# A change to a kernel

A Trainium2 kernel in Tile for eight cores. Each change is traced through the code before it is run; then its result is given, and at the end why.

## The inputs

From the reference program:

~~~python
D_MODEL = 1024
BATCH = 1
SEQ = 512
DEPTH = 1
RET_HEADS = 4
RET_HEAD_DIM = 128
RET_WIDTH = RET_HEADS * RET_HEAD_DIM
RET_CHUNK = 128
RET_ROPE_BASE = 10000.0
ATT_HEADS = 8
ATT_HEAD_DIM = 64
ATT_WIDTH = ATT_HEADS * ATT_HEAD_DIM
ATT_ROT_DIM = ATT_HEAD_DIM // 4
ATT_ROPE_BASE = 500000.0
MOBA_BLOCK = 256
MOBA_TOPK = 3
QUERY_BLOCK = 128
MIX_WIDTH = RET_WIDTH + ATT_WIDTH
IN_WIDTH = 4 * RET_WIDTH + 3 * ATT_WIDTH
FFN_DIM = 2816
NORM_EPS = 1e-6
kernel_name = "hybrid_retention_moba_macaron"
_drawn_inputs = setup_float32
def setup_float32(seed: int = 0) -> dict:
    key = jax.random.key(0)
    ks = jax.random.split(key, 16)
    L = DEPTH
    def w(k, shape, fan_in):
        return jax.random.normal(k, shape, jnp.float32) * fan_in ** -0.5
    def gain(k, shape):
        return 1.0 + 0.02 * jax.random.normal(k, shape, jnp.float32)
    return {
        "x": jax.random.normal(ks[0], (BATCH, SEQ, D_MODEL), jnp.float32),
        "ffn1_norm_w": gain(ks[1], (L, D_MODEL)),
        "ffn1_w_gate": w(ks[2], (L, D_MODEL, FFN_DIM), D_MODEL),
        "ffn1_w_up": w(ks[3], (L, D_MODEL, FFN_DIM), D_MODEL),
        "ffn1_w_down": w(ks[4], (L, FFN_DIM, D_MODEL), FFN_DIM),
        "mix_norm_w": gain(ks[5], (L, D_MODEL)),
        "w_in": w(ks[6], (L, D_MODEL, IN_WIDTH), D_MODEL),
        "ret_out_beta": gain(ks[7], (L, RET_WIDTH)),
        "q_norm_w": gain(ks[8], (L, ATT_HEAD_DIM)),
        "k_norm_w": gain(ks[9], (L, ATT_HEAD_DIM)),
        "att_out_beta": gain(ks[10], (L, ATT_WIDTH)),
        "w_out": w(ks[11], (L, MIX_WIDTH, D_MODEL), MIX_WIDTH),
        "ffn2_norm_w": gain(ks[12], (L, D_MODEL)),
        "ffn2_w_gate": w(ks[13], (L, D_MODEL, FFN_DIM), D_MODEL),
        "ffn2_w_up": w(ks[14], (L, D_MODEL, FFN_DIM), D_MODEL),
        "ffn2_w_down": w(ks[15], (L, FFN_DIM, D_MODEL), FFN_DIM),
    }
def setup_float32(seed=0):
    import zlib
    import numpy as np
    out = dict(_drawn_inputs(seed))
    spreads = {}
    factors = {'ffn1_norm_w': 4.677,
     'ret_out_beta': 8.0,
     'q_norm_w': 5.873,
     'k_norm_w': 5.07,
     'att_out_beta': 4.955,
     'ffn2_norm_w': 8.0}
    for name, (base, spread) in spreads.items():
        noise = np.random.default_rng([zlib.crc32(name.encode()), seed]).standard_normal(out[name].shape)
        drawn = base * np.exp(spread * noise) if base else spread * noise
        out[name] = __import__('jax').numpy.asarray(drawn.astype(out[name].dtype))
    for name, factor in factors.items():
        out[name] = (out[name] * factor).astype(out[name].dtype)
    return out
def setup_inputs():
    return {k: jnp.asarray(v).astype(jnp.bfloat16) for k, v in setup_float32(0).items()}
~~~

## The kernel

This version passes the check below. Lines that stand in the diff are not repeated here, as marked.

~~~python
import numpy as np
import ml_dtypes
import concourse.bass as bass
from concourse import mybir
# ... lines 5 to 19 stand in the diff
        "ffn1_w_up": (None, None, C8),
        "ffn1_w_down": (None, C8, None),
        "ffn2_w_gate": (None, None, C8),
        "ffn2_w_up": (None, None, C8),
        "ffn2_w_down": (None, C8, None),
        "ret_out_beta": (None, C8),
        "att_out_beta": (None, C8),
    }
def _consts():
    bf = ml_dtypes.bfloat16
    p = np.arange(128)
    ident = np.eye(128, dtype=np.float32)
    sel = (p[:, None] % 16 == np.arange(16)[None, :]).astype(np.float32)
    ones = np.full((128, 128), 1.0 / 1024, np.float32)
    cmask = np.where(p[None, :] <= p[:, None], 0.0, NEG).astype(np.float32)
    cb = np.concatenate([ident, sel, ones, cmask], axis=1).astype(bf)
    tok = np.arange(512, dtype=np.float64)
    inv = 10000.0 ** (-np.arange(64, dtype=np.float64) * 2.0 / 128)
    ang = tok[:, None] * inv[None, :]
    rt = np.concatenate([np.cos(ang), np.sin(ang)], axis=1)
    inv2 = 500000.0 ** (-np.arange(8, dtype=np.float64) * 2.0 / 16)
    ang2 = tok[:, None] * inv2[None, :]
    at = np.concatenate([np.cos(ang2), np.sin(ang2)], axis=1)
    tab = np.concatenate([rt, at], axis=1).astype(np.float32)
    tab = tab.reshape(4, 128, 144).transpose(1, 0, 2).copy()
    dec = np.zeros((4, 128, 512), np.float64)
    for h in range(4):
# ... lines 47 to 53 stand in the diff
    x = ins["x"][0]
    out = outs[0][0]
    cb_np, tab_np, dec_np, id_np = _consts()
    cb_d = nc.inline_tensor(cb_np, name="cbt")
    tab_d = nc.inline_tensor(tab_np, name="tabt")
    dec_d = nc.inline_tensor(dec_np, name="dect")
    id_d = nc.inline_tensor(id_np, name="idt")
    with (
        tc.sbuf_pool(name="one", bufs=1) as one,
        tc.sbuf_pool(name="wk", bufs=2) as wk,
        tc.psum_pool(name="ps", bufs=8) as psp,
# ... lines 65 to 109 stand in the diff
            (256, 64, pid * 64 + 2048), (320, 64, pid * 64 + 2560),
            (384, 64, pid * 64 + 1024), (448, 64, (hd * 4 + 1 - pid) * 64 + 1024),
            (512, 64, pid * 64 + 1536), (576, 64, pid * 64 + 3072),
# ... lines 113 to 149 stand in the diff
                inc = cc.remote_dma_broadcast_einops(dst, src, remote_sem=sm, rearrange="R (S p) f -> S (R p) f")
                cc.wait_inc(sm, inc, acquire=[dst])
            def ag(dst, src, pat):
# ... lines 153 to 238 stand in the diff
            akT = one.tile([64, 512], FP, name="akT")
            vv = one.tile([128, 4, 128], FP, name="vv")
            av = one.tile([128, 4, 64], FP, name="av")
# ... lines 242 to 280 stand in the diff
                V.tensor_tensor(out=rot[:], in0=p1[:, 0:256].rearrange("p (k d) -> p k d", k=4), in1=cos4, op=ALU.mult)
                u = wk.tile([128, 2, 2, 64], F32, name="u")
                sin2 = tab[:, T, 64:128].unsqueeze(1).to_broadcast([128, 2, 64])
# ... lines 284 to 311 stand in the diff
                P.matmul(pa[:, 0:n], aqT[:, c], akT[:, 0:n], start=True, stop=False)
                P.matmul(pa[:, T * 128:n], ident, cmask, start=False, stop=True)
                pr = psum()
                for J in range(T + 1):
# ... lines 316 to 376 stand in the diff
                    P.matmul(ps[0:16, :], sel, rcv[2][T][:, k * 512:(k + 1) * 512], start=True, stop=True)
                    V.scalar_tensor_tensor(out=f_[:, k * 512:(k + 1) * 512], in0=ps[0:16, :], scalar=32.0,
# ... lines 379 to 410 stand in the diff
~~~

## The check

Each version is built for the chip and then run in the instruction-level simulator with its race detector on. The run must end, and the outputs must be finite and agree with the reference within bounds. A version can fail by a data race, a semaphore race, a deadlock, NaN or inf, wrong values, a read of memory that it has not written, or a refusal by the build. The simulator fills memory that was never written with NaN and refuses most reads of bytes that still belong to an earlier tile. Tile gives a tile its slot at its first write; tiles of one tag take their slots in the order in which the code first writes them, while other ready work may be reordered; a deadlock over slots is found when the kernel is built.

## Change 1, to the kernel above

~~~diff
--- before.py
+++ after.py
@@ -5,15 +5,14 @@
 BF = mybir.dt.bfloat16
 FP = mybir.dt.float16
 F32 = mybir.dt.float32
-I32 = mybir.dt.int32
 ACT = mybir.ActivationFunctionType
 ALU = mybir.AluOpType
 AX = mybir.AxisListType
+ET = mybir.EngineType
 C8 = ("core_a", "core_b", "hbm")
 GROUPS = [list(range(8))]
 EPS = 1e-6
 NEG = -1e30
-FS = [(0, 128), (128, 128), (256, 96)]
 def input_shard_spec():
     return {
         "ffn1_w_gate": (None, None, C8),
@@ -47,7 +46,34 @@
         lg = np.log(1.0 - 2.0 ** (-5.0 - h))
         diff = np.arange(512)[None, :] - p[:, None]
         dec[h] = np.where(diff >= 0, np.exp(np.maximum(diff, 0) * lg), 0.0) * 128 ** -0.5
-    return cb, tab.reshape(128, 576), dec.astype(bf), ident
+    return cb, tab.reshape(128, 576), dec.astype(np.float32), ident
+class Plan:
+    def __init__(self):
+        self.u = {}
+    def add(self, name, emit, dur, deps=(), at=0.0):
+        self.u[name] = dict(emit=emit, dur=dur, deps=list(deps), at=at)
+    def order(self):
+        succ = {n: [] for n in self.u}
+        for n, d in self.u.items():
+            for m, lat in d["deps"]:
+                succ[m].append((n, lat))
+        tail = {}
+        for n in reversed(list(self.u)):
+            tail[n] = self.u[n]["dur"] + max([lat + tail[m] for m, lat in succ[n]], default=0.0)
+        done, t, left, seq = {}, 0.0, list(self.u), []
+        while left:
+            ready = {}
+            for n in left:
+                if all(m in done for m, _ in self.u[n]["deps"]):
+                    ready[n] = max([self.u[n]["at"]] + [done[m] + lat for m, lat in self.u[n]["deps"]])
+            first = min(ready.values())
+            t = max(t, first)
+            n = max((k for k in ready if ready[k] <= t + 0.1), key=lambda k: tail[k])
+            t = max(t, ready[n]) + self.u[n]["dur"]
+            done[n] = t
+            left.remove(n)
+            seq.append(n)
+        return seq, t
 def kernel(tc, ins, outs):
     nc = tc.nc
     V, S, P, G = nc.vector, nc.scalar, nc.tensor, nc.gpsimd
@@ -65,45 +91,52 @@
     ):
         def psum():
             return psp.tile([128, 512], F32, name="bank")
-        def psum_bf(dt=FP):
+        def psum_h(dt=FP):
             return psp.tile([128, 1024], dt, name="bankb", tag="bank")
+        xt = [one.tile([128, 1024], BF, name=f"xt{t}") for t in range(4)]
+        cb = one.tile([128, 400], BF, name="cb")
+        ident, sel, ones, cmask = cb[:, 0:128], cb[:, 128:144], cb[:, 144:272], cb[:, 272:400]
+        w1 = [one.tile([128, 8, 384], BF, name=f"w1_{i}") for i in range(2)] + [one.tile([128, 3, 1024], BF, name="w1_2")]
+        w2 = [one.tile([128, 8, 384], BF, name=f"w2_{i}") for i in range(2)] + [one.tile([128, 3, 1024], BF, name="w2_2")]
+        vec = one.tile([25, 128], BF, name="vec")
+        eps = one.tile([128, 1], F32, name="eps")
+        xown = one.tile([64, 1024], BF, name="xown")
+        win = one.tile([128, 8, 640], BF, name="win")
+        tab = one.tile([128, 4, 144], F32, name="tab")
+        dec = one.tile([128, 512], F32, name="dec")
+        qkw = one.tile([128, 2, 64], BF, name="qkw")
+        idf = one.tile([128, 128], F32, name="idf")
+        wo = one.tile([128, 1024], BF, name="wo")
+        V.memset(eps[:], EPS)
+        for w in (w1, w2):
+            for i in range(2):
+                G.memset(w[i][:, :, 352:384], 0.0)
+            G.memset(w[2][96:128, 2, :], 0.0)
+        def load_gu(w, src):
+            r = src[0].rearrange("(t p) f -> p t f", p=128)
+            return [nc.sync.dma_start(out=w[:, q * 4:q * 4 + 4, 0:352], in_=r[:, q * 4:q * 4 + 4, :]) for q in range(2)]
+        def load_d(w, src):
+            return [nc.sync.dma_start(out=w[:, 0:2, :], in_=src[0][0:256, :].rearrange("(t p) f -> p t f", p=128)),
+                    nc.sync.dma_start(out=w[0:96, 2, :], in_=src[0][256:352, :])]
+        def load_x(t):
+            nc.sync.dma_start(out=xt[t][:], in_=x[t * 128:(t + 1) * 128, :])
+        load_x(0)
+        nc.sync.dma_start(out=cb[:], in_=cb_d[:, :])
+        nc.scalar.dma_start(out=vec[0:8, :], in_=ins["ffn1_norm_w"][0].rearrange("(a b) -> a b", b=128))
+        nc.scalar.dma_start(out=vec[8:16, :], in_=ins["mix_norm_w"][0].rearrange("(a b) -> a b", b=128))
+        nc.scalar.dma_start(out=vec[16:24, :], in_=ins["ffn2_norm_w"][0].rearrange("(a b) -> a b", b=128))
+        nc.scalar.dma_start(out=vec[24:25, 0:64], in_=ins["ret_out_beta"][:, :])
+        nc.scalar.dma_start(out=vec[24:25, 64:128], in_=ins["att_out_beta"][:, :])
+        load_gu(w1[0], ins["ffn1_w_gate"])
+        load_x(1)
+        load_gu(w1[1], ins["ffn1_w_up"])
+        load_x(2)
+        load_d(w1[2], ins["ffn1_w_down"])
+        load_x(3)
         pid = nc.sync.partition_id()
         hd = pid // 2
-        cb = one.tile([128, 400], BF, name="cb")
-        nc.sync.dma_start(out=cb[:], in_=cb_d[:, :])
-        ident, sel, ones, cmask = cb[:, 0:128], cb[:, 128:144], cb[:, 144:272], cb[:, 272:400]
-        identh = one.tile([128, 128], FP, name="identh")
-        V.tensor_copy(identh[:], ident)
-        xt = [one.tile([128, 1024], BF, name=f"xt{t}") for t in range(4)]
-        for t in range(2):
-            nc.sync.dma_start(out=xt[t][:], in_=x[t * 128:(t + 1) * 128, :])
-        vec = one.tile([25, 128], BF, name="vec")
-        for i, k in enumerate(["ffn1_norm_w", "mix_norm_w", "ffn2_norm_w"]):
-            nc.scalar.dma_start(out=vec[i * 8:(i + 1) * 8, :], in_=ins[k][0].rearrange("(a b) -> a b", b=128))
-        nc.scalar.dma_start(out=vec[24:25, 0:64], in_=ins["ret_out_beta"][:, :])
-        nc.scalar.dma_start(out=vec[24:25, 64:128], in_=ins["att_out_beta"][:, :])
-        wg1 = one.tile([128, 8, 352], BF, name="wg1")
-        wu1 = one.tile([128, 8, 352], BF, name="wu1")
-        wg2 = one.tile([128, 8, 352], BF, name="wg2")
-        wu2 = one.tile([128, 8, 352], BF, name="wu2")
-        wd1 = one.tile([128, 3, 1024], BF, name="wd1")
-        wd2 = one.tile([128, 3, 1024], BF, name="wd2")
-        def load_gu(w, src):
-            r = src[0].rearrange("(t p) f -> p t f", p=128)
-            for q in range(2):
-                nc.sync.dma_start(out=w[:, q * 4:q * 4 + 4, :], in_=r[:, q * 4:q * 4 + 4, :])
-        def load_d(w, src):
-            nc.sync.dma_start(out=w[:, 0:2, :], in_=src[0][0:256, :].rearrange("(t p) f -> p t f", p=128))
-            nc.sync.dma_start(out=w[0:96, 2, :], in_=src[0][256:352, :])
-        load_gu(wg1, ins["ffn1_w_gate"])
-        load_gu(wu1, ins["ffn1_w_up"])
-        for t in range(2, 4):
-            nc.sync.dma_start(out=xt[t][:], in_=x[t * 128:(t + 1) * 128, :])
-        load_d(wd1, ins["ffn1_w_down"])
-        xown = one.tile([64, 1024], BF, name="xown")
         for t in range(4):
             nc.sync.dma_start(out=xown[t * 16:(t + 1) * 16, :], in_=x[bass.ds(pid * 16 + t * 128, 16), :])
-        win = one.tile([128, 8, 640], BF, name="win")
         w_in = ins["w_in"][0].rearrange("(t p) f -> p t f", p=128)
         cols = [
             (0, 128, hd * 128), (128, 128, hd * 128 + 512),
@@ -113,37 +146,26 @@
         ]
         for o, n, src in cols:
             nc.sync.dma_start(out=win[:, :, o:o + n], in_=w_in[:, :, bass.ds(src, n)])
-        tab = one.tile([128, 4, 144], F32, name="tab")
         nc.sync.dma_start(out=tab[:].rearrange("p a b -> p (a b)"), in_=tab_d[:, :])
-        dec = one.tile([128, 512], BF, name="dec")
         nc.sync.dma_start(out=dec[:], in_=dec_d[bass.ds(hd, 1), :, :].rearrange("a p f -> (a p) f"))
-        qkw = one.tile([128, 2, 64], BF, name="qkw")
         nc.sync.dma_start(out=qkw[:, 0, :], in_=ins["q_norm_w"][:, :].partition_broadcast(128).rearrange("p a b -> p (a b)"))
         nc.sync.dma_start(out=qkw[:, 1, :], in_=ins["k_norm_w"][:, :].partition_broadcast(128).rearrange("p a b -> p (a b)"))
-        idf = one.tile([128, 128], F32, name="idf")
         nc.sync.dma_start(out=idf[:], in_=id_d[:, :])
-        wo = one.tile([128, 1024], BF, name="wo")
         w_out = ins["w_out"][0]
         nc.sync.dma_start(out=wo[0:64, :], in_=w_out[bass.ds(pid * 64, 64), :])
         nc.sync.dma_start(out=wo[64:128, :], in_=w_out[bass.ds(pid * 64 + 512, 64), :])
-        load_gu(wg2, ins["ffn2_w_gate"])
-        load_gu(wu2, ins["ffn2_w_up"])
-        load_d(wd2, ins["ffn2_w_down"])
+        late = load_gu(w2[0], ins["ffn2_w_gate"]) + load_gu(w2[1], ins["ffn2_w_up"]) + load_d(w2[2], ins["ffn2_w_down"])
+        def after(dma, inst):
+            tc.add_manual_dep(dma.ins, inst.ins.name, mybir.DependencyInfo(mybir.DependencyClass.Sync, mybir.DependencyReason.DATA),
+                              reason="later weights stay behind the first exchanges")
         rcv = [[one.tile([128, 1024], FP, name=f"rcv{s}_{t}") for t in range(4)] for s in range(3)]
-        agb = [[one.tile([128, 8, 256], FP, name=f"agb{s}_{h}") for h in range(2)] for s in range(2)]
+        agb = [[one.tile([128, 8, 128], FP, name=f"agb{s}_{t}") for t in range(4)] for s in range(2)]
         fin = [one.tile([128, 1024], BF, name=f"fin{t}") for t in range(4)]
         shared = [r[:] for s in rcv for r in s] + [a[:] for s in agb for a in s] + [f[:] for f in fin]
-        def rsqrt(v, shape, tg):
-            y = wk.tile(shape, F32, name="rs_y" + tg)
-            t_ = wk.tile(shape, F32, name="rs_t" + tg)
-            V.tensor_scalar(out=y[:].bitcast(I32), in0=v.bitcast(I32), scalar1=-0.5, scalar2=float(0x5F3759DF),
-                            op0=ALU.mult, op1=ALU.add)
-            for _ in range(3):
-                V.tensor_tensor(out=t_[:], in0=y[:], in1=y[:], op=ALU.mult)
-                V.scalar_tensor_tensor(out=t_[:], in0=t_[:], scalar=-0.5, in1=v, op0=ALU.mult, op1=ALU.mult)
-                V.scalar_tensor_tensor(out=y[:], in0=t_[:], scalar=1.5, in1=y[:], op0=ALU.add, op1=ALU.mult)
-            return y
-        with tc.collective(replica_groups=GROUPS, shared_outs=shared, sems=20) as cc:
+        with (
+            tc.collective(replica_groups=GROUPS, shared_outs=shared, sems=24) as cc,
+            tc.manual_schedule(engines={ET.PE, ET.DVE, ET.Activation, ET.Pool}),
+        ):
             sems = list(cc.sems)
             def a2a(dst, src):
                 sm = sems.pop()
@@ -153,86 +175,102 @@
                 sm = sems.pop()
                 inc = cc.remote_dma_broadcast_einops(dst, src, remote_sem=sm, repeat=pat)
                 cc.wait_inc(sm, inc, acquire=[dst])
+            def rsqrt(out_, v, scale, tg):
+                l_ = wk.tile([128, v.shape[1]], F32, name="ln" + tg)
+                S.activation(out=l_[:], in_=v, func=ACT.Ln, scale=scale, bias=eps[:])
+                S.activation(out=out_, in_=l_[:], func=ACT.Exp, scale=-0.5)
+            plan = Plan()
+            identh = one.tile([128, 128], FP, name="identh")
             wv = one.tile([128, 25], F32, name="wv")
-            pv = psum_bf(BF)
-            P.transpose(pv[:, 0:25], vec[:], ident[0:25, 0:25])
-            V.tensor_copy(wv[:], pv[:, 0:25])
-            xnT = [one.tile([128, 8, 256], FP, name=f"xnT{h}") for h in range(2)]
-            def prep(t):
+            wh = one.tile([128, 1], F32, name="wh")
+            xnT = [one.tile([128, 8, 128], FP, name=f"xnT{h}") for h in range(4)]
+            def u_wv():
+                pv = psum_h(BF)
+                P.transpose(pv[:, 0:25], vec[:], ident[0:25, 0:25])
+                V.tensor_copy(wv[:], pv[:, 0:25])
+                V.tensor_copy(identh[:], ident)
+            def u_prep(t):
                 junk = wk.tile([128, 1024], BF, name="junk")
                 v = wk.tile([128, 1], F32, name="v0")
                 S.activation(out=junk[:], in_=xt[t][:], func=ACT.Square, accum_out=v[:])
-                V.tensor_scalar(out=v[:], in0=v[:], scalar1=1.0 / 1024, scalar2=EPS, op0=ALU.mult, op1=ALU.add)
-                r = rsqrt(v[:], [128, 1], "1")
-                xn = wk.tile([128, 1024], FP, name="xn")
-                V.tensor_scalar(out=xn[:], in0=xt[t][:], scalar1=r[:], scalar2=None, op0=ALU.mult)
-                pt = psum_bf()
-                for dt in range(8):
-                    P.transpose(pt[:, dt * 128:(dt + 1) * 128], xn[:, dt * 128:(dt + 1) * 128], identh[:])
-                V.tensor_tensor(out=xnT[t // 2][:, :, (t % 2) * 128:(t % 2) * 128 + 128],
-                                in0=pt[:].rearrange("p (a b) -> p a b", a=8),
-                                in1=wv[:, 0:8].unsqueeze(2).to_broadcast([128, 8, 128]), op=ALU.mult)
-            xoT = [one.tile([128, 8, 32], F32, name=f"xoT{h}") for h in range(2)]
-            def prep_own():
-                pt = psum_bf(BF)
+                r = wk.tile([128, 1], F32, name="r0")
+                rsqrt(r[:], v[:], 1.0 / 1024, "0")
+                dg = wk.tile([128, 128], FP, name="dg")
+                V.tensor_scalar(out=dg[:], in0=ident, scalar1=r[:], scalar2=None, op0=ALU.mult)
+                for k in range(2):
+                    pt = psum()
+                    for d in range(4):
+                        dt = k * 4 + d
+                        P.matmul(pt[:, d * 128:(d + 1) * 128], xt[t][:, dt * 128:(dt + 1) * 128], dg[:], start=True, stop=True)
+                    V.tensor_tensor(out=xnT[t][:, k * 4:k * 4 + 4, :], in0=pt[:].rearrange("p (a b) -> p a b", a=4),
+                                    in1=wv[:, k * 4:k * 4 + 4].unsqueeze(2).to_broadcast([128, 4, 128]), op=ALU.mult)
+            xoT = one.tile([128, 8, 64], F32, name="xoT")
+            def u_own():
+                pt = psum_h(BF)
                 for dt in range(8):
                     P.transpose(pt[:, dt * 64:(dt + 1) * 64], xown[:, dt * 128:(dt + 1) * 128], ident[0:64, 0:64])
-                for h in range(2):
-                    V.tensor_copy(xoT[h][:], pt[:, 0:512].rearrange("p (a b) -> p a b", a=8)[:, :, h * 32:h * 32 + 32])
-            def ffn_half(s, h, rhs, wg, wu, wd):
-                hT = wk.tile([128, 3, 256], FP, name="hT")
-                for f, (fo, fs) in enumerate(FS):
-                    ps = psum()
+                S.copy(xoT[:].rearrange("p a b -> p (a b)"), pt[:, 0:512])
+            st = {}
+            def u_gate(s, T, rhs, w):
+                pg = psum()
+                for f in range(3):
                     for dt in range(8):
-                        P.matmul(ps[0:fs, 0:256], wg[:, dt, fo:fo + fs], rhs(dt), start=dt == 0, stop=dt == 7)
+                        P.matmul(pg[:, f * 128:(f + 1) * 128], w[0][:, dt, f * 128:(f + 1) * 128], rhs(dt), start=dt == 0, stop=dt == 7)
+                e = wk.tile([128, 384], F32, name="e")
+                S.activation(out=e[:], in_=pg[:, 0:384], func=ACT.Exp, scale=-1.0)
+                V.tensor_scalar(out=e[:], in0=e[:], scalar1=1.0, scalar2=None, op0=ALU.add)
+                V.reciprocal(e[:], e[:])
+                st[s, T] = pg, e
+            def u_up(s, T, rhs, w):
+                pg, e = st[s, T]
+                pu = psum()
+                for f in range(3):
                     for dt in range(8):
-                        P.matmul(ps[0:fs, 256:512], wu[:, dt, fo:fo + fs], rhs(dt), start=dt == 0, stop=dt == 7)
-                    sg = wk.tile([128, 256], F32, name="sg")
-                    S.activation(out=sg[0:fs, :], in_=ps[0:fs, 0:256], func=ACT.Silu)
-                    V.scalar_tensor_tensor(out=hT[0:fs, f, :], in0=ps[0:fs, 256:512], scalar=1.0 / 64, in1=sg[0:fs, :],
-                                           op0=ALU.mult, op1=ALU.mult)
-                for t in range(2):
-                    y = wk.tile([128, 1024], FP, name="y")
-                    for n in range(2):
-                        ps = psum()
-                        for f, (fo, fs) in enumerate(FS):
-                            P.matmul(ps[:], hT[0:fs, f, t * 128:(t + 1) * 128], wd[0:fs, f, n * 512:(n + 1) * 512],
-                                     start=f == 0, stop=f == 2)
-                        if n == 0:
-                            S.copy(y[:, 0:512], ps[:])
-                        else:
-                            V.tensor_copy(y[:, 512:1024], ps[:])
-                    a2a(rcv[s][h * 2 + t][:], y[:])
-            def reduce_half(s, h, res, scale, wcol):
+                        P.matmul(pu[:, f * 128:(f + 1) * 128], w[1][:, dt, f * 128:(f + 1) * 128], rhs(dt), start=dt == 0, stop=dt == 7)
+                V.scalar_tensor_tensor(out=e[:], in0=pg[:, 0:384], scalar=1.0 / 64, in1=e[:], op0=ALU.mult, op1=ALU.mult)
+                hT = wk.tile([128, 384], FP, name="hT")
+                V.tensor_tensor(out=hT[:], in0=pu[:, 0:384], in1=e[:], op=ALU.mult)
+                st[s, T] = hT
+            def u_down(s, T, n, w):
+                hT = st[s, T]
+                if n == 0:
+                    st["y", s, T] = wk.tile([128, 1024], FP, name="y")
+                y = st["y", s, T]
                 ps = psum()
-                p3 = ps[:, 0:256].rearrange("p (a b) -> p a b", a=8)
-                for t in range(2):
-                    for dt in range(8):
-                        P.matmul(p3[:, dt, t * 16:(t + 1) * 16], rcv[s][h * 2 + t][:, dt * 128:(dt + 1) * 128], sel,
-                                 start=True, stop=True)
-                x1 = one.tile([128, 8, 32], F32, name=f"xr{s}_{h}")
-                V.scalar_tensor_tensor(out=x1[:], in0=p3, scalar=scale, in1=res, op0=ALU.mult, op1=ALU.add)
-                sq = wk.tile([128, 8, 32], BF, name="sq")
+                for f in range(3):
+                    P.matmul(ps[:], hT[:, f * 128:(f + 1) * 128], w[2][:, f, n * 512:(n + 1) * 512], start=f == 0, stop=f == 2)
+                evac(y, ps, n)
+                if n == 1:
+                    a2a(rcv[s][T][:], y[:])
+            def evac(y, ps, n):
+                if n == 0:
+                    S.copy(y[:, 0:512], ps[:])
+                else:
+                    V.tensor_copy(y[:, 512:1024], ps[:])
+            def u_sum(s, T, res, scale, wcol):
+                ps = psum()
+                p3 = ps[:, 0:128].rearrange("p (a b) -> p a b", a=8)
+                for dt in range(8):
+                    P.matmul(p3[:, dt, :], rcv[s][T][:, dt * 128:(dt + 1) * 128], sel, start=True, stop=True)
+                x1 = one.tile([128, 8, 16], F32, name=f"xr{s}_{T}")
+                i = V.scalar_tensor_tensor(out=x1[:], in0=p3, scalar=scale, in1=res(), op0=ALU.mult, op1=ALU.add)
+                sq = wk.tile([128, 8, 16], BF, name="sq")
                 S.activation(out=sq[:], in_=x1[:], func=ACT.Square)
-                xw = wk.tile([128, 8, 32], F32, name="xw")
-                G.tensor_tensor(out=xw[:], in0=x1[:], in1=wv[:, wcol:wcol + 8].unsqueeze(2).to_broadcast([128, 8, 32]), op=ALU.mult)
+                xw = wk.tile([128, 8, 16], F32, name="xw")
+                V.tensor_tensor(out=xw[:], in0=x1[:], in1=wv[:, wcol:wcol + 8].unsqueeze(2).to_broadcast([128, 8, 16]), op=ALU.mult)
+                st["x", s, T] = x1, sq, xw
+                return i
+            def u_norm(s, T):
+                x1, sq, xw = st["x", s, T]
                 pm = psum()
                 for dt in range(8):
-                    P.matmul(pm[:, 0:32], ones, sq[:, dt, :], start=dt == 0, stop=dt == 7)
-                v = wk.tile([128, 32], F32, name="v32")
-                V.tensor_scalar(out=v[:], in0=pm[:, 0:32], scalar1=EPS, scalar2=None, op0=ALU.add)
-                r = rsqrt(v[:], [128, 32], "32")
-                hn = wk.tile([128, 256], FP, name="hn")
-                if s == 0:
-                    for t in range(2):
-                        V.tensor_tensor(out=hn[:].rearrange("p (k d t) -> p d t k", k=16, d=8)[:, :, t, :],
-                                        in0=xw[:, :, t * 16:t * 16 + 16],
-                                        in1=r[:, t * 16:t * 16 + 16].unsqueeze(1).to_broadcast([128, 8, 16]), op=ALU.mult)
-                else:
-                    V.tensor_tensor(out=hn[:].rearrange("p (d c) -> p d c", d=8), in0=xw[:],
-                                    in1=r[:].unsqueeze(1).to_broadcast([128, 8, 32]), op=ALU.mult)
-                ag(agb[s][h][:], hn[:], "R p c -> S p R c")
-                return x1
+                    P.matmul(pm[:, 0:16], ones, sq[:, dt, :], start=dt == 0, stop=dt == 7)
+                r = wk.tile([128, 16], F32, name="r16")
+                rsqrt(r[:], pm[:, 0:16], 1.0, "16")
+                hn = wk.tile([128, 128], FP, name="hn")
+                pat = "p (k d) -> p d k" if s == 0 else "p (d k) -> p d k"
+                V.tensor_tensor(out=hn[:].rearrange(pat, d=8), in0=xw[:], in1=r[:].unsqueeze(1).to_broadcast([128, 8, 16]), op=ALU.mult)
+                ag(agb[s][T][:], hn[:], "R p c -> S p R c")
             qT = one.tile([128, 512], FP, name="qT")
             kT = one.tile([128, 512], FP, name="kT")
             aqT = one.tile([64, 512], FP, name="aqT")
@@ -242,39 +280,37 @@
             gs = one.tile([128, 4, 64], F32, name="gs")
             aC = one.tile([128, 4, 2, 64], F32, name="aC")
             aS = one.tile([128, 4, 2, 16], F32, name="aS")
-            def rope_tables():
-                w_ = qkw[:].unsqueeze(1).to_broadcast([128, 4, 2, 64])
-                G.tensor_copy(aC[:], w_)
+            def u_tables():
+                V.tensor_scalar(out=qkw[:, 0, :], in0=qkw[:, 0, :], scalar1=0.125, scalar2=None, op0=ALU.mult)
+                G.tensor_copy(aC[:], qkw[:].unsqueeze(1).to_broadcast([128, 4, 2, 64]))
                 for k in range(2):
                     c_ = tab[:, :, 128:136]
                     s_ = tab[:, :, 136:144]
-                    w1 = qkw[:, k, 0:8].unsqueeze(1).to_broadcast([128, 4, 8])
-                    w2 = qkw[:, k, 8:16].unsqueeze(1).to_broadcast([128, 4, 8])
-                    G.tensor_tensor(out=aC[:, :, k, 0:8], in0=c_, in1=w1, op=ALU.mult)
-                    G.tensor_tensor(out=aC[:, :, k, 8:16], in0=c_, in1=w2, op=ALU.mult)
-                    G.tensor_tensor(out=aS[:, :, k, 0:8], in0=s_, in1=w2, op=ALU.mult)
+                    wa = qkw[:, k, 0:8].unsqueeze(1).to_broadcast([128, 4, 8])
+                    wb = qkw[:, k, 8:16].unsqueeze(1).to_broadcast([128, 4, 8])
+                    G.tensor_tensor(out=aC[:, :, k, 0:8], in0=c_, in1=wa, op=ALU.mult)
+                    G.tensor_tensor(out=aC[:, :, k, 8:16], in0=c_, in1=wb, op=ALU.mult)
+                    G.tensor_tensor(out=aS[:, :, k, 0:8], in0=s_, in1=wb, op=ALU.mult)
                     G.tensor_scalar(out=aS[:, :, k, 0:8], in0=aS[:, :, k, 0:8], scalar1=-1.0, scalar2=None, op0=ALU.mult)
-                    G.tensor_tensor(out=aS[:, :, k, 8:16], in0=s_, in1=w1, op=ALU.mult)
-            def proj(T):
-                h, t = T // 2, T % 2
-                a5 = agb[0][h][:].rearrange("p r (k d t) -> p (r k) d t", k=16, d=8)
-                p1, p2 = psum(), psum()
-                for dt in range(8):
-                    l_ = a5[:, :, dt, t]
-                    P.matmul(p1[:], l_, win[:, dt, 0:512], start=dt == 0, stop=dt == 7)
-                    P.matmul(p2[:, 0:128], l_, win[:, dt, 512:640], start=dt == 0, stop=dt == 7)
-                S.copy(vv[:, T, :], p1[:, 384:512])
-                th = wk.tile([128, 64], F32, name="th")
-                S.activation(out=th[:], in_=p2[:, 0:64], func=ACT.Tanh, scale=0.5)
-                S.copy(av[:, T, :], p2[:, 64:128])
-                V.scalar_tensor_tensor(out=gs[:, T, :], in0=th[:], scalar=1.0, in1=p2[:, 0:64], op0=ALU.add, op1=ALU.mult)
+                    G.tensor_tensor(out=aS[:, :, k, 8:16], in0=s_, in1=wa, op=ALU.mult)
+            def u_proj(T, q):
+                a4 = agb[0][T][:].rearrange("p r (k d) -> p (r k) d", k=16)
+                if q == 0:
+                    st["p", T] = psum(), psum()
+                p1, p2 = st["p", T]
+                for dt in (2 * q, 2 * q + 1):
+                    P.matmul(p1[:], a4[:, :, dt], win[:, dt, 0:512], start=dt == 0, stop=dt == 7)
+                    i = P.matmul(p2[:, 0:128], a4[:, :, dt], win[:, dt, 512:640], start=dt == 0, stop=dt == 7)
+                return i
+            def u_post(T):
+                p1, p2 = st["p", T]
                 aqk = p1[:, 256:384].rearrange("p (k d) -> p k d", k=2)
                 v = wk.tile([128, 2], F32, name="v2")
-                jk = wk.tile([128, 64], FP, name="jk")
+                jk = wk.tile([128, 64], BF, name="jk")
                 for k in range(2):
                     S.activation(out=jk[:], in_=aqk[:, k, :], func=ACT.Square, accum_out=v[:, k:k + 1])
-                V.tensor_scalar(out=v[:], in0=v[:], scalar1=1.0 / 64, scalar2=EPS, op0=ALU.mult, op1=ALU.add)
-                r = rsqrt(v[:], [128, 2], "2")
+                r = wk.tile([128, 2], F32, name="r2")
+                rsqrt(r[:], v[:], 1.0 / 64, "2")
                 rot = wk.tile([128, 4, 64], F32, name="rot")
                 rk4 = p1[:, 0:256].rearrange("p (k h d) -> p k h d", k=2, h=2)
                 cos4 = tab[:, T, 0:64].unsqueeze(1).to_broadcast([128, 4, 64])
@@ -284,28 +320,39 @@
                 V.scalar_tensor_tensor(out=u[:, :, 0, :], in0=rk4[:, :, 1, :], scalar=-1.0, in1=sin2, op0=ALU.mult, op1=ALU.mult)
                 V.tensor_tensor(out=u[:, :, 1, :], in0=rk4[:, :, 0, :], in1=sin2, op=ALU.mult)
                 qk = wk.tile([128, 384], FP, name="qk")
-                G.tensor_tensor(out=qk[:, 0:256], in0=rot[:].rearrange("p a b -> p (a b)"),
-                                in1=u[:].rearrange("p a b c -> p (a b c)"), op=ALU.add)
+                qa = qk[:, 256:384].rearrange("p (k d) -> p k d", k=2)
                 xn = wk.tile([128, 2, 64], F32, name="xna")
                 V.tensor_tensor(out=xn[:], in0=aqk, in1=r[:].unsqueeze(2).to_broadcast([128, 2, 64]), op=ALU.mult)
+                V.tensor_tensor(out=qk[:, 0:256], in0=rot[:].rearrange("p a b -> p (a b)"),
+                                in1=u[:].rearrange("p a b c -> p (a b c)"), op=ALU.add)
                 ua = wk.tile([128, 2, 16], F32, name="ua")
-                G.tensor_tensor(out=ua[:, :, 0:8], in0=xn[:, :, 8:16], in1=aS[:, T, :, 0:8], op=ALU.mult)
-                G.tensor_tensor(out=ua[:, :, 8:16], in0=xn[:, :, 0:8], in1=aS[:, T, :, 8:16], op=ALU.mult)
-                qa = qk[:, 256:384].rearrange("p (k d) -> p k d", k=2)
-                V.tensor_tensor(out=xn[:], in0=xn[:], in1=aC[:, T, :, :], op=ALU.mult)
-                G.tensor_copy(qa[:, :, 16:64], xn[:, :, 16:64])
-                G.tensor_tensor(out=qa[:, :, 0:16], in0=xn[:, :, 0:16], in1=ua[:], op=ALU.add)
-                pt = psum_bf()
+                xc = wk.tile([128, 2, 16], F32, name="xc")
+                V.tensor_tensor(out=ua[:, :, 0:8], in0=xn[:, :, 8:16], in1=aS[:, T, :, 0:8], op=ALU.mult)
+                V.tensor_tensor(out=ua[:, :, 8:16], in0=xn[:, :, 0:8], in1=aS[:, T, :, 8:16], op=ALU.mult)
+                V.tensor_tensor(out=xc[:], in0=xn[:, :, 0:16], in1=aC[:, T, :, 0:16], op=ALU.mult)
+                V.tensor_tensor(out=qa[:, :, 16:64], in0=xn[:, :, 16:64], in1=aC[:, T, :, 16:64], op=ALU.mult)
+                V.tensor_tensor(out=qa[:, :, 0:16], in0=xc[:], in1=ua[:], op=ALU.add)
+                S.copy(vv[:, T, :], p1[:, 384:512])
+                eg = wk.tile([128, 64], F32, name="eg")
+                S.activation(out=eg[:], in_=p2[:, 0:64], func=ACT.Exp, scale=-1.0)
+                S.copy(av[:, T, :], p2[:, 64:128])
+                V.tensor_scalar(out=eg[:], in0=eg[:], scalar1=1.0, scalar2=None, op0=ALU.add)
+                V.reciprocal(eg[:], eg[:])
+                V.tensor_tensor(out=gs[:, T, :], in0=p2[:, 0:64], in1=eg[:], op=ALU.mult)
+                st["qk", T] = qk
+            def u_tr(T):
+                qk = st["qk", T]
+                pt = psum_h()
+                P.transpose(pt[0:64, 256:384], qk[:, 256:320], identh[:])
+                P.transpose(pt[0:64, 384:512], qk[:, 320:384], identh[:])
                 P.transpose(pt[:, 0:128], qk[:, 0:128], identh[:])
                 P.transpose(pt[:, 128:256], qk[:, 128:256], identh[:])
-                P.transpose(pt[0:64, 256:384], qk[:, 256:320], identh[:])
-                P.transpose(pt[0:64, 384:512], qk[:, 320:384], identh[:])
                 c = slice(T * 128, T * 128 + 128)
+                S.copy(aqT[:, c], pt[0:64, 256:384])
+                V.tensor_copy(akT[:, c], pt[0:64, 384:512])
                 S.copy(qT[:, c], pt[:, 0:128])
                 V.tensor_copy(kT[:, c], pt[:, 128:256])
-                S.copy(aqT[:, c], pt[0:64, 256:384])
-                V.tensor_copy(akT[:, c], pt[0:64, 384:512])
-            def mix(T):
+            def u_score(T):
                 n = (T + 1) * 128
                 c = slice(T * 128, T * 128 + 128)
                 pa = psum()
@@ -316,61 +363,72 @@
                     m = T - J
                     P.matmul(pr[:, m * 128:(m + 1) * 128], kT[:, J * 128:(J + 1) * 128], qT[:, c], start=True, stop=True)
                 nm = wk.tile([128, 1], F32, name="nm")
-                V.reduce_max(nm[:], pa[:, 0:n], axis=AX.X)
-                V.tensor_scalar(out=nm[:], in0=nm[:], scalar1=-0.125, scalar2=None, op0=ALU.mult)
+                V.tensor_reduce(out=nm[:], in_=pa[:, 0:n], op=ALU.max, axis=AX.X, negate=True)
                 pe = wk.tile([128, 512], FP, name="pe")
                 ls = wk.tile([128, 1], F32, name="ls")
-                S.activation(out=pe[:, 0:n], in_=pa[:, 0:n], func=ACT.Exp, bias=nm[:], scale=0.125, accum_out=ls[:])
-                st = wk.tile([128, 512], FP, name="st")
-                V.tensor_tensor(out=st[:, 0:n], in0=pr[:, 0:n], in1=dec[:, 0:n], op=ALU.mult)
-                pt = psum_bf()
+                S.activation(out=pe[:, 0:n], in_=pa[:, 0:n], func=ACT.Exp, bias=nm[:], accum_out=ls[:])
+                s_ = wk.tile([128, 512], FP, name="st")
+                V.tensor_tensor(out=s_[:, 0:n], in0=pr[:, 0:n], in1=dec[:, 0:n], op=ALU.mult)
+                il = wk.tile([128, 2], F32, name="il")
+                V.memset(il[:, 0:1], 1.0)
+                V.reciprocal(il[:, 1:2], ls[:])
+                st["a", T] = pe, s_, il
+            def u_pt(T):
+                n = (T + 1) * 128
+                pe, s_, il = st["a", T]
+                pt = psum_h()
                 for J in range(T + 1):
                     P.transpose(pt[:, J * 128:(J + 1) * 128], pe[:, J * 128:(J + 1) * 128], identh[:])
                 pT = wk.tile([128, 512], FP, name="pT")
                 V.tensor_copy(pT[:, 0:n], pt[:, 0:n])
+                st["pT", T] = pT
+            def u_pv(T):
+                pe, s_, il = st["a", T]
+                pT = st["pT", T]
                 po = psum()
                 for J in range(T + 1):
                     m = T - J
-                    P.matmul(po[:, 0:128], st[:, m * 128:(m + 1) * 128], vv[:, J, :], start=J == 0, stop=J == T)
+                    P.matmul(po[:, 0:128], s_[:, m * 128:(m + 1) * 128], vv[:, J, :], start=J == 0, stop=J == T)
                 for J in range(T + 1):
                     P.matmul(po[:, 128:192], pT[:, J * 128:(J + 1) * 128], av[:, J, :], start=J == 0, stop=J == T)
-                il = wk.tile([128, 2], F32, name="il")
-                V.memset(il[:, 0:1], 1.0)
-                V.reciprocal(il[:, 1:2], ls[:])
                 ss = wk.tile([128, 2], F32, name="ss")
-                jk = wk.tile([128, 128], FP, name="jk2")
+                jk = wk.tile([128, 128], BF, name="jk2")
                 S.activation(out=jk[:], in_=po[:, 0:128], func=ACT.Square, accum_out=ss[:, 0:1])
                 S.activation(out=jk[:, 0:64], in_=po[:, 128:192], func=ACT.Square, scale=il[:, 1:2], accum_out=ss[:, 1:2])
-                V.tensor_scalar(out=ss[:, 0:1], in0=ss[:, 0:1], scalar1=1.0 / 128, scalar2=EPS, op0=ALU.mult, op1=ALU.add)
-                V.tensor_scalar(out=ss[:, 1:2], in0=ss[:, 1:2], scalar1=1.0 / 64, scalar2=EPS, op0=ALU.mult, op1=ALU.add)
-                r = rsqrt(ss[:], [128, 2], "2")
-                V.tensor_tensor(out=r[:], in0=r[:], in1=il[:], op=ALU.mult)
+                l_ = wk.tile([128, 2], F32, name="lnm")
+                S.activation(out=l_[:, 0:1], in_=ss[:, 0:1], func=ACT.Ln, scale=1.0 / 128, bias=eps[:])
+                S.activation(out=l_[:, 1:2], in_=ss[:, 1:2], func=ACT.Ln, scale=1.0 / 64, bias=eps[:])
+                r = wk.tile([128, 2], F32, name="rm")
+                S.activation(out=r[:], in_=l_[:], func=ACT.Exp, scale=-0.5)
                 mx = wk.tile([128, 128], FP, name="mx")
                 V.scalar_tensor_tensor(out=mx[:, 0:64], in0=po[:, 0:64], scalar=r[:, 0:1], in1=gs[:, T, :], op0=ALU.mult, op1=ALU.mult)
-                V.tensor_scalar(out=mx[:, 64:128], in0=po[:, 128:192], scalar1=r[:, 1:2], scalar2=None, op0=ALU.mult)
-                pm = psum_bf()
-                P.transpose(pm[:, 0:128], mx[:], identh[:])
+                V.tensor_scalar(out=mx[:, 64:128], in0=po[:, 128:192], scalar1=r[:, 1:2], scalar2=il[:, 1:2], op0=ALU.mult, op1=ALU.mult)
+                st["mx", T] = mx
+            def u_tm(T):
+                pm = psum_h()
+                P.transpose(pm[:, 0:128], st["mx", T][:], identh[:])
                 mT = wk.tile([128, 128], FP, name="mT")
                 V.tensor_scalar(out=mT[:], in0=pm[:, 0:128], scalar1=wv[:, 24:25], scalar2=None, op0=ALU.mult)
+                st["mT", T] = mT
+            def u_wo(T):
+                mT = st["mT", T]
                 y = wk.tile([128, 1024], FP, name="y")
                 for k in range(2):
                     pw = psum()
                     P.matmul(pw[:], mT[:], wo[:, k * 512:(k + 1) * 512], start=True, stop=True)
-                    if k == 0:
-                        S.copy(y[:, 0:512], pw[:])
-                    else:
-                        V.tensor_copy(y[:, 512:1024], pw[:])
+                    evac(y, pw, k)
                 a2a(rcv[1][T][:], y[:])
-            def xtok(T, x2):
+            def u_xtok(T):
+                x2 = st["x", 1, T][0]
                 xo = one.tile([16, 1024], F32, name=f"xo{T}")
-                t = T % 2
                 for k in range(2):
                     pt = psum()
                     for d in range(4):
-                        P.transpose(pt[0:16, d * 128:(d + 1) * 128], x2[:, k * 4 + d, t * 16:(t + 1) * 16], idf[:])
+                        P.transpose(pt[0:16, d * 128:(d + 1) * 128], x2[:, k * 4 + d, :], idf[:])
                     S.copy(xo[:, k * 512:(k + 1) * 512], pt[0:16, :])
-                return xo
-            def final(T, xo):
+                st["xo", T] = xo
+            def u_final(T):
+                xo = st["xo", T]
                 f_ = wk.tile([16, 1024], BF, name="f_")
                 for k in range(2):
                     ps = psum()
@@ -379,32 +437,45 @@
                                            in1=xo[:, k * 512:(k + 1) * 512], op0=ALU.mult, op1=ALU.add)
                 ag(fin[T][:], f_[:], "R p f -> S (R p) f")
                 nc.sync.dma_start(out=out[T * 128:(T + 1) * 128, :], in_=fin[T][:])
-            prep(0)
-            prep(1)
-            ffn_half(0, 0, lambda dt: xnT[0][:, dt, :], wg1, wu1, wd1)
-            prep(2)
-            prep(3)
-            prep_own()
-            V.tensor_scalar(out=wv[0:64, 24:25], in0=wv[0:64, 24:25], scalar1=0.5, scalar2=None, op0=ALU.mult)
-            rope_tables()
-            ffn_half(0, 1, lambda dt: xnT[1][:, dt, :], wg1, wu1, wd1)
-            x1a = reduce_half(0, 0, xoT[0][:], 32.0, 8)
-            proj(0)
-            proj(1)
-            x1b = reduce_half(0, 1, xoT[1][:], 32.0, 8)
-            mix(0)
-            mix(1)
-            proj(2)
-            proj(3)
-            x2a = reduce_half(1, 0, x1a[:], 1.0, 16)
-            mix(2)
-            mix(3)
-            def rhs2(h):
-                a5 = agb[1][h][:].rearrange("p r (d t k) -> p d t r k", d=8, t=2)
-                return lambda dt: a5[:, dt, :, :, :]
-            ffn_half(2, 0, rhs2(0), wg2, wu2, wd2)
-            x2b = reduce_half(1, 1, x1b[:], 1.0, 16)
-            xo = [xtok(0, x2a), xtok(1, x2a), xtok(2, x2b), xtok(3, x2b)]
-            ffn_half(2, 1, rhs2(1), wg2, wu2, wd2)
+            ev = {}
+            plan.add("wv", u_wv, 0.1)
             for T in range(4):
-                final(T, xo[T])
+                plan.add(f"pp{T}", lambda T=T: u_prep(T), 0.6, [("wv", 0.2)] + ([(f"pp{T-1}", 0.0)] if T else []),
+                         at=[2.5, 6.0, 8.5, 11.0][T])
+            plan.add("own", u_own, 0.4, [("pp3", 0.0)], at=15.0)
+            plan.add("tab", u_tables, 0.0, at=20.0)
+            def ffn(s, T, rhs, w, first):
+                plan.add(f"G{s}{T}", lambda: u_gate(s, T, rhs, w), 1.6, first)
+                plan.add(f"U{s}{T}", lambda: u_up(s, T, rhs, w), 1.6, [(f"G{s}{T}", 0.0)])
+                plan.add(f"D{s}{T}0", lambda: u_down(s, T, 0, w), 0.8, [(f"U{s}{T}", 1.3)])
+                plan.add(f"D{s}{T}1", lambda: u_down(s, T, 1, w), 0.8, [(f"D{s}{T}0", 0.0)])
+            for T in range(4):
+                ffn(0, T, lambda dt, T=T: xnT[T][:, dt, :], w1, [(f"pp{T}", 1.5)])
+            for T in range(4):
+                def sum0(T=T):
+                    ev["S", T] = u_sum(0, T, lambda: xoT[:, :, T * 16:T * 16 + 16], 32.0, 8)
+                def pr(T, q):
+                    ev["P", T] = u_proj(T, q)
+                    if q == 3:
+                        u_post(T)
+                plan.add(f"S0{T}", sum0, 0.25, [(f"D0{T}1", 2.4), ("own", 0.5)])
+                plan.add(f"O0{T}", lambda T=T: u_norm(0, T), 0.15, [(f"S0{T}", 1.0)])
+                for q in range(4):
+                    plan.add(f"P{T}{q}", lambda T=T, q=q: pr(T, q), 0.66, [(f"P{T}{q-1}", 0.0)] if q else [(f"O0{T}", 2.8)])
+                plan.add(f"T{T}", lambda T=T: u_tr(T), 0.25, [(f"P{T}3", 2.6), ("tab", 0.0)])
+                plan.add(f"C{T}", lambda T=T: u_score(T), 0.15 + 0.14 * T, [(f"T{k}", 0.6) for k in range(T + 1)])
+                plan.add(f"E{T}", lambda T=T: u_pt(T), 0.06 * (T + 1), [(f"C{T}", 1.3 + 0.2 * T)])
+                plan.add(f"V{T}", lambda T=T: u_pv(T), 0.1 * (T + 1), [(f"E{T}", 0.6)])
+                plan.add(f"M{T}", lambda T=T: u_tm(T), 0.06, [(f"V{T}", 1.9)])
+                plan.add(f"W{T}", lambda T=T: u_wo(T), 0.53, [(f"M{T}", 0.5)])
+                plan.add(f"S1{T}", lambda T=T: u_sum(1, T, lambda: st["x", 0, T][0][:], 1.0, 16), 0.25, [(f"W{T}", 2.4)])
+                plan.add(f"O1{T}", lambda T=T: u_norm(1, T), 0.15, [(f"S1{T}", 1.0)])
+                plan.add(f"X{T}", lambda T=T: u_xtok(T), 0.4, [(f"S1{T}", 0.5)])
+            for T in range(4):
+                ffn(2, T, lambda dt, T=T: agb[1][T][:].rearrange("p r (d k) -> p d r k", d=8)[:, dt, :, :], w2, [(f"O1{T}", 2.8)])
+                plan.add(f"Z{T}", lambda T=T: u_final(T), 0.55, [(f"D2{T}1", 2.4), (f"X{T}", 0.3)])
+            seq, total = plan.order()
+            for n in seq:
+                plan.u[n]["emit"]()
+            for i, key in enumerate([("S", 0), ("S", 0), ("S", 1), ("S", 1), ("S", 2), ("S", 2)]):
+                after(late[i], ev[key])
~~~

### Trace

1. The diff, hunk by hunk.
- Header: drops `I32` and `FS`, adds `ET`.
- `_consts`: `dec` becomes float32. The new `Plan` orders named units by ready time and longest tail.
- Setup: gate and up weights padded to 384 columns, down weights' third block padded to 128 rows, tiles declared early, `eps` added, `late` DMAs kept.
- `agb` becomes four tiles per stage. Semaphores go from 20 to 24. `tc.manual_schedule` covers PE, DVE, Activation and Pool.
- `rsqrt` becomes Ln then Exp. Prep uses a diagonal matmul.
- The FFN splits into `u_gate`, `u_up`, `u_down` per token tile (tags `e`, `hT`, `y`, `bank`).
- The reduction splits into `u_sum` and `u_norm`.
- Tables, projection, scores and output become units, with softmax scale folded into `qkw`.
- The tail registers units and emits them in `plan.order()`.

2. Padding. `G.memset(w[i][:, :, 352:384], 0.0)` and `G.memset(w[2][96:128, 2, :], 0.0)` cover what the loads leave: columns 352:384 and, in block 2, rows 96:128. Padded rows give gate 0, so e = 0.5 and hT = 0, multiplied by zero weights. Every byte read by the three f blocks of 128 has a writer.

3. Range of the new Silu. `ACT.Exp, scale=-1.0` is taken of the gate. `ffn2_norm_w` has factor 8, so the gate's spread is about 8; 45 would be beyond five spreads, and exp(45) is about 3e19, finite in F32. hT is gate times up over 64, about 31 at that size, within float16. No overflow is in sight.

4. Semaphores. Exchanges: four `a2a` for stage 0, four `ag` for stage 0, four plus four for stage 1, four plus four for stage 2. That is 24, matching `sems=24`.

5. Does `u_post` read `aC` and `aS` before `u_tables` writes them? `P{T}3` calls `u_post`, yet only `T{T}` depends on "tab". The answer depends on the order the plan computes, so it is run by hand.

6. Tails, from the end.
- Z 0.55, D2·1 3.75, D2·0 4.55, U2 7.45, G2 9.05, O1 12.0, S1 13.25, W 16.18, M 16.74.
- V3 19.04, E3 19.88, C3 22.35, T 23.2, so tab 23.2.
- P3 26.46 and P0 28.44; O0 31.39, S0 32.64.
- D0·1 = 0.8 + 2.4 + 32.64 = 35.84. D0·0 = 36.64. U0 = 1.6 + 1.3 + 36.64 = 39.54. G0 = 41.14.
- own 33.54. pp3 43.24, pp2 43.84, pp1 44.44.

7. The order, by time.
- wv at 0. pp0 2.5 to 3.1. G00 4.6 to 6.2. pp1 to 6.8. U00 to 8.4. pp2 8.5 to 9.1. G01 to 10.7.
- At 10.7 the ready units are U01, D000 and G02 (ready 10.6); G02 has the longest tail and runs to 12.3.
- pp3 to 12.9. U01 to 14.5. G03 (ready 14.4) to 16.1.
- At 16.1: U02 (39.54), U03, D000 (36.64). U02 runs to 17.7, U03 to 19.3.
- At 19.3: D000, D010, D020 (ready 19.0), all 36.64. D000 to 20.1, D010 to 20.9, D020 to 21.7, D030 to 22.5.
- Only then the second halves (35.84): D001 to 23.3, D011, D021, D031 to 25.7. own to 26.1.
- S00 is ready at 26.6, so at 26.1 "tab" is the only candidate and is taken.
So "tab" is emitted before any P unit, and step 5's question closes on `left.remove(n)` in that order.

8. The same order is now held against the two-slot pool. `tc.sbuf_pool(name="wk", bufs=2)` gives each tag two slots.
- Tag `e`: e0 in G00, e1 in G01, e2 in G02, e3 in G03. e2 needs e0's last reader, in U00, emitted before G02. e3 needs U01, emitted before G03. This tag is served.
- Tag `hT`: hT0 in U00, hT1 in U01, hT2 in U02, hT3 in U03. hT2 takes hT0's slot, and hT0's readers are the `P.matmul(ps[:], hT[:, f * 128:(f + 1) * 128], ...)` of D000 and of D001. D001 is emitted after D020 and D030.

9. Do those waits close a cycle? The DVE instruction `V.tensor_tensor(out=hT[:], in0=pu[:, 0:384], ...)` of U02 cannot start until D001's matmuls have read hT0. On PE the order is U02, U03, D000, D010, D020, D030, D001. D020's matmuls read hT2, which is not written. PE therefore stops at D020 (or sooner), and D001 stands behind it.
- hT2 write waits for D001; D001 waits behind D020; D020 waits for hT2. That is a cycle.

10. Could a reordering of PE work break it? `manual_schedule` lists `ET.PE`, and its exact rule is not printed. Even if D001 could move, its `ps = psum()` has tag `bank`, and so has D020's. Tiles of one tag are first written in code order, and the first write of D020's bank is the matmul that reads hT2. D001's bank may not be first written before that. The cycle stands without any assumption on PE order.

11. Tag `y` has a similar knot. y0 is made in D000, y1 in D010, y2 in D020. y2's `S.copy(y[:, 0:512], ps[:])` needs y0 released, but y0 is last read by `a2a(rcv[s][T][:], y[:])` inside D001, with y0's upper half written there too. Activation's y2 copy waits for D001; D021's evacuations and D030's y3 follow in like manner.

12. Other places, briefly.
- `dg` is float16 against bf16 `xt`; both are 2-byte operands and accumulation is fp32.
- `negate=True` on the max, with 0.125 folded into `qkw[:, 0, :]`, gives the same exponent as before. That DVE scaling of `qkw` precedes its Pool readers in `u_tables`.
- `late` has six entries (2 + 2 + 2), matching the six keys; each key is set by `sum0` before the loop that reads `ev`.
- SBUF per partition: weights 36,864 bytes, `rcv` 24,576, `agb` 16,384, `win` 10,240, the rest smaller. The total is well under the roughly 208 KiB the Trainium skill's SBUF page gives as usable.

13. Weighing. The padding, range, table order and semaphore count hold. The plan ranks units only by tail and knows nothing of slots: it puts three first halves of the down projection ahead of any second half, while `hT` and `y` have two slots. The order is computed by plain Python from constants, so the cycle is the same on every schedule and in stage 0, before any data is exchanged. The forecast is a deadlock over slots, found when the kernel is built.

Verdict before the run: it deadlocks (chance of passing: 4 in 100).

### Result

The version deadlocked.

~~~text
concourse.bass_interp.DeadlockException: Deadlock detected!
Tile hT_505 (needed by I-506, InstTensorTensor from kernel.py::232) is waiting for a slot of tag 'hT' (without tag= or offset=, a tile's tag is its name) of pool 'wk' (bufs=2); all of that tag's slots are held by hT_320, hT_398.
If the tiles on a line above must be live at the same time, raise bufs= for their tag or give some of them another tag.
Core 0, ins I-167, InstDMACopy from kernel.py::117 deadlocked waiting for instruction I-619, InstTensorScalarPtr from kernel.py::256 to complete in instruction I-167
Core 0, ins I-168, InstDMACopy from kernel.py::117 deadlocked waiting for instruction I-619, InstTensorScalarPtr from kernel.py::256 to complete in instruction I-168
Core 0, ins I-171, InstDMACopy from kernel.py::119 deadlocked waiting for instruction I-649, InstTensorScalarPtr from kernel.py::256 to complete in instruction I-171
Core 0, ins I-172, InstDMACopy from kernel.py::120 deadlocked waiting for instruction I-649, InstTensorScalarPtr from kernel.py::256 to complete in instruction I-172
Core 0, ins I-532, InstTensorScalarPtr from kernel.py::230 deadlocked waiting for instruction I-506, InstTensorTensor from kernel.py::232 to start in instruction I-532
Core 0, ins I-534, InstTensorTensor from kernel.py::232 deadlocked waiting for instruction I-532, InstTensorScalarPtr from kernel.py::230 to complete in instruction I-534
Core 0, ins I-534, InstTensorTensor from kernel.py::232 deadlocked waiting for instruction I-506, InstTensorTensor from kernel.py::232 to start in instruction I-534
Core 0, ins I-549, InstMatmult from kernel.py::241
~~~

## Trying a fix

Steps 8 and 9 found it: `hT_505`, the third `hT` tile, first written in U02, waits while `hT_320` and `hT_398` await D001 and D011. `y` repeats it. The repair is four slots for tiles carried between units, also `e`, `xw`, `sq`, `qk`, `st`, `il` and `mx`; parity names give them.

~~~diff
--- before.py
+++ after.py
@@ -217,5 +217,5 @@
                     for dt in range(8):
                         P.matmul(pg[:, f * 128:(f + 1) * 128], w[0][:, dt, f * 128:(f + 1) * 128], rhs(dt), start=dt == 0, stop=dt == 7)
-                e = wk.tile([128, 384], F32, name="e")
+                e = wk.tile([128, 384], F32, name=f"e{T % 2}")
                 S.activation(out=e[:], in_=pg[:, 0:384], func=ACT.Exp, scale=-1.0)
                 V.tensor_scalar(out=e[:], in0=e[:], scalar1=1.0, scalar2=None, op0=ALU.add)
@@ -229,5 +229,5 @@
                         P.matmul(pu[:, f * 128:(f + 1) * 128], w[1][:, dt, f * 128:(f + 1) * 128], rhs(dt), start=dt == 0, stop=dt == 7)
                 V.scalar_tensor_tensor(out=e[:], in0=pg[:, 0:384], scalar=1.0 / 64, in1=e[:], op0=ALU.mult, op1=ALU.mult)
-                hT = wk.tile([128, 384], FP, name="hT")
+                hT = wk.tile([128, 384], FP, name=f"hT{T % 2}")
                 V.tensor_tensor(out=hT[:], in0=pu[:, 0:384], in1=e[:], op=ALU.mult)
                 st[s, T] = hT
@@ -235,5 +235,5 @@
                 hT = st[s, T]
                 if n == 0:
-                    st["y", s, T] = wk.tile([128, 1024], FP, name="y")
+                    st["y", s, T] = wk.tile([128, 1024], FP, name=f"y{T % 2}")
                 y = st["y", s, T]
                 ps = psum()
@@ -255,7 +255,7 @@
                 x1 = one.tile([128, 8, 16], F32, name=f"xr{s}_{T}")
                 i = V.scalar_tensor_tensor(out=x1[:], in0=p3, scalar=scale, in1=res(), op0=ALU.mult, op1=ALU.add)
-                sq = wk.tile([128, 8, 16], BF, name="sq")
+                sq = wk.tile([128, 8, 16], BF, name=f"sq{T % 2}")
                 S.activation(out=sq[:], in_=x1[:], func=ACT.Square)
-                xw = wk.tile([128, 8, 16], F32, name="xw")
+                xw = wk.tile([128, 8, 16], F32, name=f"xw{T % 2}")
                 V.tensor_tensor(out=xw[:], in0=x1[:], in1=wv[:, wcol:wcol + 8].unsqueeze(2).to_broadcast([128, 8, 16]), op=ALU.mult)
                 st["x", s, T] = x1, sq, xw
@@ -320,5 +320,5 @@
                 V.scalar_tensor_tensor(out=u[:, :, 0, :], in0=rk4[:, :, 1, :], scalar=-1.0, in1=sin2, op0=ALU.mult, op1=ALU.mult)
                 V.tensor_tensor(out=u[:, :, 1, :], in0=rk4[:, :, 0, :], in1=sin2, op=ALU.mult)
-                qk = wk.tile([128, 384], FP, name="qk")
+                qk = wk.tile([128, 384], FP, name=f"qk{T % 2}")
                 qa = qk[:, 256:384].rearrange("p (k d) -> p k d", k=2)
                 xn = wk.tile([128, 2, 64], F32, name="xna")
@@ -368,7 +368,7 @@
                 ls = wk.tile([128, 1], F32, name="ls")
                 S.activation(out=pe[:, 0:n], in_=pa[:, 0:n], func=ACT.Exp, bias=nm[:], accum_out=ls[:])
-                s_ = wk.tile([128, 512], FP, name="st")
+                s_ = wk.tile([128, 512], FP, name=f"st{T % 2}")
                 V.tensor_tensor(out=s_[:, 0:n], in0=pr[:, 0:n], in1=dec[:, 0:n], op=ALU.mult)
-                il = wk.tile([128, 2], F32, name="il")
+                il = wk.tile([128, 2], F32, name=f"il{T % 2}")
                 V.memset(il[:, 0:1], 1.0)
                 V.reciprocal(il[:, 1:2], ls[:])
@@ -401,5 +401,5 @@
                 r = wk.tile([128, 2], F32, name="rm")
                 S.activation(out=r[:], in_=l_[:], func=ACT.Exp, scale=-0.5)
-                mx = wk.tile([128, 128], FP, name="mx")
+                mx = wk.tile([128, 128], FP, name=f"mx{T % 2}")
                 V.scalar_tensor_tensor(out=mx[:, 0:64], in0=po[:, 0:64], scalar=r[:, 0:1], in1=gs[:, T, :], op0=ALU.mult, op1=ALU.mult)
                 V.tensor_scalar(out=mx[:, 64:128], in0=po[:, 128:192], scalar1=r[:, 1:2], scalar2=il[:, 1:2], op0=ALU.mult, op1=ALU.mult)
@@ -413,5 +413,5 @@
             def u_wo(T):
                 mT = st["mT", T]
-                y = wk.tile([128, 1024], FP, name="y")
+                y = wk.tile([128, 1024], FP, name=f"y{T % 2}")
                 for k in range(2):
                     pw = psum()
~~~

Four slots let D020 and D030 precede D001. The computed order also emits S02 before O00, C2 before V0 and G22 before U20, so `xw`, `st` and `e` would have locked next. The new slots add about 14 KiB, for roughly 201 of 208 KiB. The four projection pairs fill all eight banks, but no unit asks for a ninth before one is freed. Space and untested numerics remain the risks. Chance of passing: 70 in 100.

The patched version passed the check.

The run confirms that the patched version builds and agrees with the reference in the simulator; it was not run on a chip. It does not test any one tag alone. The patch cures the fault for the check, keeps the unit order and gives up about 14 KiB of SBUF. "`y` repeats it" is false: no queue that D001 needs waits on `y`. Nor did `sq`, `qk`, `st` and `mx` need four slots, since their last readers are PE instructions that do not wait for the blocked write. With C2 before V0 it is `il` that would lock, not `st`. `st` would only wait for V0's first matmul, which does not read `pT`. The last reader of `il` is V0's DVE write of `mx`, queued behind C2's `V.memset(il[:, 0:1], 1.0)`. Ordering `D{s}{T}1` earlier in `Plan` is another place to cure `hT`, but it does not by itself move the last readers of `xw`, `il` and `e`.

## Why change 1 failed

The deciding rule is Tile's, and the message reports the wait: a tile takes its slot at its first write and waits for the last use, read or write, of the tile that held it. It becomes a deadlock when that last use is queued behind a user of the waiting tile. Before the change `ffn_half` wrote one `hT` and emitted all its down projections in the same call, so two slots were enough.

On a chip. The build stops while the instructions are being ordered, so no program exists and nothing reaches a chip.

The trace in hindsight. The forecast was right. Steps 8 to 10 decided it.

Step 7, "pp2 8.5 to 9.1": the ids show U01 emitted before pp3 and G02, which the plan does only if G01 runs before pp2. 398 − 320 = 78 = 1 + 29 (G01) + 21 (pp2) + 27, and 505 − 398 = 107 = 1 + 21 + 29 + 29 + 27. The tie at 8.5 fell the other way; U02 and U03 still precede every D.

Step 8, "This tag is served": true of stage 0 only. In stage 2 the order emits G22 before U20, and U20's DVE read of `e` stands behind G22's DVE work on the third `e`, so with two slots `e` would lock there.

Step 11, "a similar knot": false. D001 needs PE, `V.tensor_copy` and the send, not Activation, so `y2` would only wait.

Step 12, "the rest smaller": the four `xo` tiles take 16,384 bytes per partition, more than `win`, and with both `wk` slots the printed tiles come to about 187 KiB, inside the 208 KiB but not well under it.

Step 13, "three first halves": four.

The failing run says nothing of the values in steps 3 and 12. The patched version passed with the same arithmetic, so no overflow or wrong value arose on these inputs.

To carry over. When a change lets a computed order emit units that share rotating tags, list for each tag the tiles live between first write and last use in that order, and compare with `bufs`; then check on which engines the last use stands, since a full tag deadlocks only if that use cannot run until the waiting tile is written, whether through a queue, through data or through another tag's slots.
